# A change to a kernel

A Trainium2 kernel in Tile. Each change is traced through the code before it is run; then its result is given, and at the end why.

## The inputs

From the reference program:

~~~python
D_MODEL = 1024
BATCH = 1
SEQ = 256
DEPTH = 4
DEC_BATCH = 8
DEC_SEQ = 1
PAST_LEN = 2048
PAGE_SIZE = 128
N_MIXERS = 3
N_POOL_LAYERS = (DEPTH + 2) // 3
N_GDN_LAYERS = (DEPTH + 1) // 3
N_RET_LAYERS = DEPTH // 3
POOL_WINDOWS = (2, 4, 8, 16)
N_POOL_GROUPS = len(POOL_WINDOWS)
POOL_GROUP = D_MODEL // N_POOL_GROUPS
POOL_BUF = max(POOL_WINDOWS) - 1
GDN_HEADS = 8
GDN_DK = D_MODEL // GDN_HEADS
GDN_DV = D_MODEL // GDN_HEADS
GDN_CONV = 4
GDN_CONV_CH = GDN_HEADS * (2 * GDN_DK + GDN_DV)
GDN_IN = GDN_CONV_CH + GDN_HEADS * GDN_DV + 2 * GDN_HEADS
RET_HEADS = 8
RET_DK = D_MODEL // RET_HEADS
RET_DV = 2 * RET_DK
RET_IN = 2 * RET_HEADS * RET_DK + 2 * RET_HEADS * RET_DV
ROPE_BASE = 10000.0
D_FF = -(-8 * D_MODEL // (3 * 256)) * 256
CHUNK = 64
DN_ALPHA = (2 * DEPTH) ** 0.25
DN_BETA = (8 * DEPTH) ** -0.25
LN_EPS = 1e-5
RMS_EPS = 1e-6
kernel_name = 'hybrid_pool_gdn_retention_decode_step'
F32 = jnp.float32
~~~

The reference program's inputs, by name, type and shape:

~~~text
x_prompt: float32 [1, 256, 1024]
x_sample: float32 [8, 1, 1024]
state_pool: float32 [2, 8, 15, 1024]
state_gdn_conv: float32 [1, 8, 3, 3072]
state_gdn: float32 [1, 8, 8, 128, 128]
state_ret: float32 [1, 8, 8, 128, 256]
pool_w: float32 [2, 4, 256, 256]
pool_scale: float32 [2, 1024]
gdn_w_in: float32 [1, 1024, 4112]
gdn_conv_w: float32 [1, 4, 3072]
gdn_a_log: float32 [1, 8]
gdn_dt_bias: float32 [1, 8]
gdn_norm_g: float32 [1, 128]
gdn_w_out: float32 [1, 1024, 1024]
ret_w_in: float32 [1, 1024, 6144]
ret_w_out: float32 [1, 2048, 1024]
ffn_w13: float32 [4, 1024, 5632]
ffn_w2: float32 [4, 2816, 1024]
ln_g: float32 [4, 2, 1024]
ln_b: float32 [4, 2, 1024]
~~~

## The kernel

This version passes the check below. Parts that the changes do not touch are left out, as marked.

~~~python
import math
from contextlib import ExitStack
import numpy as np
import concourse.bass as bass
import concourse.tile as tile
from concourse import mybir
from concourse.bass import ds
from concourse._compat import with_exitstack
F32 = mybir.dt.float32
F32R = mybir.dt.float32r
AF = mybir.ActivationFunctionType
ALU = mybir.AluOpType
ADD, SUB, MUL, MAX, MIN, POW = ALU.add, ALU.subtract, ALU.mult, ALU.max, ALU.min, ALU.pow
AX = mybir.AxisListType
P = 128
TP = 256
NB = 8
T = TP + NB
KB = 8
DEPTH = 4
FB = 22
H = 8
ALPHA = (2 * DEPTH) ** 0.25
LN_EPS = 1e-5
RMS_EPS = 1e-6
DK = 128
# ... lines 27 to 29 left out
GS = 8
# ... lines 31 to 43 left out
VL, VN = {}, 0
# ... lines 45 to 47 left out
def make_consts():
# ... lines 49 to 80 left out
    sc = DK ** -0.5
    rope[:, 0], rope[:, 1], rope[:, 2], rope[:, 3] = cos2, sin2, cos2 * sc, sin2 * sc
    dec = np.zeros((H, P, 384))
# ... lines 84 to 91 left out
def body(ctx: ExitStack, tc: tile.TileContext, ap):
    nc = tc.nc
    V, S, G, PE = nc.vector, nc.scalar, nc.gpsimd, nc.tensor
    pers = ctx.enter_context(tc.tile_pool(name="pers", bufs=1))
    wp = ctx.enter_context(tc.tile_pool(name="wp", bufs=3))
    lnp = ctx.enter_context(tc.tile_pool(name="lnp", bufs=1))
    pmm = ctx.enter_context(tc.tile_pool(name="pmm", bufs=4, space=bass.MemoryType.PSUM))
    psm = ctx.enter_context(tc.tile_pool(name="psm", bufs=4, space=bass.MemoryType.PSUM))
    drp = ctx.enter_context(tc.tile_pool(name="drp", bufs=2, space=bass.MemoryType.DRAM))
# ... lines 101 to 103 left out
    xh = pers.tile([P, KB, T], F32R, name="xh")
    xl = pers.tile([P, KB, T], F32R, name="xl")
# ... lines 106 to 110 left out
    def W(name, i, n=1):
        o, _ = VL[name]
        return vec[:, o + i:o + i + n]
    ident, U, neg, ones, o1024, o256 = (C(n) for n in ("ident", "u", "neg", "ones", "o1024", "o256"))
    mhalf = pers.tile([P, 24], F32, name="mhalf")
# ... lines 116 to 126 left out
    def nm(s):
        uid[0] += 1
        return f"{s}_{uid[0]}"
    def mm_ps():
        return pmm.tile([P, T + 2], F32, tag="mm", name=nm("mm"))
    def sm_ps(shape):
        return psm.tile(shape, F32, tag="sm", name=nm("sm"))
# ... lines 134 to 142 left out
        raw = wp.tile([P, CW], F32, tag="raw", name=nm("raw"))
# ... lines 144 to 151 left out
    def proj2(src, rh, rl):
        n = rh.shape[2]
        hl = chunk(src)
        p0, p1 = mm_ps(), mm_ps()
        for k in range(KB):
            for e, ps in enumerate((p0, p1)):
                mm3(ps[:, :n], hl[k // 4], (k % 4) * 256 + e * 128, 128, rh[:, k], rl[:, k], k == 0, k == KB - 1)
        return p0, p1
    class LN:
        def __init__(self, idx, defer):
# ... lines 162 to 164 left out
            self.s1 = lnp.tile([P, T], F32, tag="s1", name=nm("s1"))
            self.s2 = lnp.tile([P, T], F32, tag="s2", name=nm("s2"))
            if defer:
                self.zh = pers.tile([P, KB, T + 2], F32R, tag="xz", name=nm("zh"), bufs=2)
                self.zl = pers.tile([P, KB, T + 2], F32R, tag="xz", name=nm("zl"), bufs=2)
# ... lines 170 to 173 left out
        def centre(self, m):
# ... lines 175 to 179 left out
            sq = lnp.tile([P, T], F32, tag="sq", name=nm("sq"), bufs=2)
# ... lines 181 to 203 left out
        def stats(self):
# ... lines 205 to 218 left out
            V.scalar_tensor_tensor(r, t, 1.5, r, ADD, MUL)
            V.tensor_tensor(mr, mr, r, MUL)
            self.r, self.mr = r, mr
            self.ng = lnp.tile([P, KB], F32, tag="ng", name=nm("ng"))
            G.tensor_scalar(self.ng, W("lng", self.idx * 8, 8), -1.0, None, MUL)
        def apply(self, m, split=True):
            u = lnp.tile([P, T], F32, tag="u", name=nm("u"), bufs=2)
            S.activation(u, self.mr, AF.Identity, scale=self.ng[:, m:m + 1], bias=W("lnb", self.idx * 8 + m))
            y = lnp.tile([P, T], F32, tag="y", name=nm("y"), bufs=2)
            V.scalar_tensor_tensor(y, self.d[:, m], self.g(m), self.r, MUL, MUL)
            G.tensor_tensor(x[:, m], y, u, ADD)
            if split:
                S.copy(xh[:, m], x[:, m])
                V.tensor_tensor(xl[:, m], x[:, m], xh[:, m].bitcast(F32), SUB)
        def unfold(self, ps, out, n=P):
            wc = lnp.tile([P, 2], F32, tag="wc", name=nm("wc"), bufs=2)
            S.activation(wc[:n], ps[:n, T:T + 2], AF.Copy)
            V.tensor_scalar(wc[:n, 0:1], wc[:n, 0:1], -1.0, None, MUL)
            u = lnp.tile([P, T], F32, tag="u", name=nm("u"), bufs=2)
            S.activation(u[:n], self.mr[:n], AF.Identity, scale=wc[:n, 0:1], bias=wc[:n, 1:2])
            V.tensor_tensor(out, ps[:n, 0:T], self.r[:n], MUL)
            G.tensor_tensor(out, out, u[:n], ADD)
    def resid(ln, m, ps):
        V.scalar_tensor_tensor(ln.d[:, m], x[:, m], ALPHA, ps, MUL, ADD)
        ln.block(m)
    def ffn(l, pln):
        with tc.tile_pool(name=f"ffn{l}", bufs=1) as fp:
            gh = fp.tile([P, FB, T], F32R, name=nm("gh"))
            gl = fp.tile([P, FB, T], F32R, name=nm("gl"))
            def evac(j, pa, pb):
                s = fp.tile([P, T], F32, tag="s", name=nm("s"), bufs=2)
                S.activation(s, pa, AF.Silu)
                V.tensor_tensor(s, s, pb, MUL)
                S.copy(gh[:, j], s)
                V.tensor_tensor(gl[:, j], s, gh[:, j].bitcast(F32), SUB)
            for j in range(FB):
                if j < ND:
                    pss = proj2(ap["w13"][l, j], pln.zh, pln.zl)
                    if j == 0:
                        pln.stats()
                    ab = [fp.tile([P, T], F32, tag="ab", name=nm("ab"), bufs=4) for _ in range(2)]
                    for e in range(2):
                        pln.unfold(pss[e], ab[e])
                    evac(j, *ab)
                    for m in range(KB * j // ND, KB * (j + 1) // ND):
                        pln.apply(m)
                else:
                    pa, pb = proj2(ap["w13"][l, j], xh, xl)
# ... lines 267 to 280 left out
            if not ln.defer:
                ln.stats()
                for m in range(KB):
                    ln.apply(m, split=False)
# ... lines 285 to 287 left out
    def pool_layer(l, j, _):
        with tc.tile_pool(name=f"pool{l}", bufs=1) as pp:
            st = pp.tile([P, KB, NB, 15], F32, name=nm("st"))
            nc.scalar.dma_start(st, ap["pst"][j])
# ... lines 292 to 294 left out
            ss = pp.tile([P, KB, NB], F32, name=nm("ss"))
            for g in range(4):
                win = 2 << g
                b0 = 2 * g
                V.tensor_reduce(ss[:, b0:b0 + 2], st[:, b0:b0 + 2, :, 16 - win:15], AX.X, ADD)
# ... lines 300 to 305 left out
            for g in range(4):
# ... lines 307 to 309 left out
                src = xb
                for i in range(g + 1):
                    sh = 1 << i
                    dst = pp.tile([P, 2, T], F32, tag=f"s{'g' if g == 3 else ''}", name=nm("sw"), bufs=2)
                    E.tensor_tensor(dst[:, :, sh:TP], src[:, :, sh:TP], src[:, :, 0:TP - sh], ADD)
                    S.copy(dst[:, :, 0:sh], src[:, :, 0:sh])
                    src = dst
                V.tensor_tensor(dst[:, :, TP:T], ss[:, b0:b0 + 2], xb[:, :, TP:T], ADD)
                V.tensor_tensor(dst[:, :, 0:16], dst[:, :, 0:16], co[:, b0:b0 + 2], MUL)
                V.scalar_tensor_tensor(dst, dst, 1.0 / (2 << g), xb, MUL, SUB)
                S.copy(ph[:, b0:b0 + 2], dst)
                V.tensor_tensor(pl[:, b0:b0 + 2], dst, ph[:, b0:b0 + 2].bitcast(F32), SUB)
                S.mul(ax[:, b0:b0 + 2], xb, ALPHA)
                for e in range(2):
                    ps = mm_ps()
                    for kk in range(2):
                        mm3(ps[:, 0:T], hl[g // 2], (g % 2) * 512 + kk * 256 + e * 128, 128, ph[:, b0 + kk], pl[:, b0 + kk], kk == 0, kk == 1)
                    m = b0 + e
                    V.scalar_tensor_tensor(ln.d[:, m], ps[:, 0:T], W("psc", j * 8 + m), ax[:, m], MUL, ADD)
                    ln.block(m)
            npt = pp.tile([P, KB, NB, 15], F32, name=nm("npt"))
            G.tensor_copy(npt[:, :, :, 0:14], st[:, :, :, 1:15])
            G.tensor_copy(npt[:, :, :, 14], x[:, :, TP:T])
            nc.scalar.dma_start(ap["pool_s"][j], npt)
            npp = pp.tile([P, KB, 15], F32, name=nm("npp"))
            G.tensor_copy(npp, x[:, :, TP - 15:TP])
            nc.scalar.dma_start(ap["pool_p"][j], npp)
            return ln
    def out_proj2(src, nk, o, ln, ms):
        hl = chunk(src)
        pss = [mm_ps() for _ in ms]
        for k in range(nk):
            for e, ps in enumerate(pss):
                t = k * len(ms) + e
# ... lines 344 to 357 stand in the diff
        nc.scalar.dma_start(wba, ap["gba"])
        cs = gp.tile([P, 24, 3, NB], F32, name="cs")
        nc.scalar.dma_start(cs, ap["gcs"])
        lev = gp.tile([P, 7, P], F32, name="lev")
        nc.scalar.dma_start(lev, ap["lev"])
        kd = [gp.tile([P, NB * 40], F32, name=f"kd{i}") for i in range(2)]
        for t in kd:
            G.memset(t, 0.0)
        pre = gp.tile([P, 24, NB], F32, name="pre")
        ptmp = gp.tile([P, 24, NB], F32, name="ptmp")
        cw = vec[:, VL["cw"][0]:VL["cw"][0] + 96].rearrange("p (b j) -> p b j", j=4)
        for j in range(3):
            dst = pre if j == 0 else ptmp
            G.tensor_tensor(dst, cs[:, :, j], cw[:, :, j:j + 1].to_broadcast([P, 24, NB]), MUL)
            if j:
                G.tensor_tensor(pre, pre, ptmp, ADD)
        cvp = gp.tile([P, 24, 3], F32, name="cvp")
        for j in range(2):
            G.tensor_copy(cs[:, :, j], cs[:, :, j + 1])
        def conv(ps, blk, dst):
            w = lambda j: W("cw", blk * 4 + j)
            S.activation(dst[:, 0:TP], ps[:, 0:TP], AF.Copy, scale=w(3))
            V.scalar_tensor_tensor(dst[:, TP:T], ps[:, TP:T], w(3), pre[:, blk], MUL, ADD)
            for j in (2, 1, 0):
                o = 3 - j
                V.scalar_tensor_tensor(dst[:, o:TP], ps[:, 0:TP - o], w(j), dst[:, o:TP], MUL, ADD)
# ... lines 384 to 406 stand in the diff
            mm3(psb[:16], (bh, bl), k * 16, 16, pln.zh[:, k], pln.zl[:, k], k == 0, k == KB - 1)
        pln.stats()
        baf = gp.tile([16, T], F32, tag="ab", name="baf", bufs=2)
        pln.unfold(psb, baf, 16)
        pst = sm_ps([P, 3, 16])
        ba = gp.tile([P, 3, 16], F32, name="ba")
        V.memset(ba, 0.0)
        for t in range(3):
            n = P if t < 2 else NB
            PE.transpose(pst[:n, t], baf[:, t * P:t * P + n], ident[:16, :16])
        V.tensor_copy(ba[:, 0:2], pst[:, 0:2])
        V.tensor_copy(ba[:NB, 2], pst[:NB, 2])
        bc = lambda a: a.unsqueeze(1).to_broadcast([P, 3, 8])
        def gt(name):
            return gp.tile([P, 3, 8], F32, name=name)
        g, s, s2, po = (gt(n) for n in ("g", "gs", "gs2", "gpo"))
        ex = gp.tile([P, 3, 16], F32, name="ex")
        rc = gp.tile([P, 3, 16], F32, name="rc")
        beta, e = rc[:, :, 0:8], ex[:, :, 8:16]
        G.tensor_tensor(g, ba[:, :, 8:16], bc(W("dtb", 0, 8)), ADD)
        G.tensor_scalar(ex[:, :, 0:8], ba[:, :, 0:8], -1.0, None, MUL)
        V.scalar_tensor_tensor(e, g, -1.0, g, MUL, MIN)
        S.activation(ex, ex, AF.Exp)
        G.tensor_scalar(rc[:, :, 0:8], ex[:, :, 0:8], 1.0, None, ADD)
        G.tensor_scalar(rc[:, :, 8:16], e, 2.0, None, ADD)
        V.reciprocal(rc, rc)
        G.tensor_tensor(s, rc[:, :, 8:16], e, MUL)
        G.tensor_tensor(s2, s, s, MUL)
        G.tensor_scalar(po, s2, 1.0 / 15, 1.0 / 13, MUL, ADD)
        for c in (11, 9, 7, 5, 3, 1):
            G.tensor_tensor(po, po, s2, MUL)
            G.tensor_scalar(po, po, 1.0 / c, None, ADD)
# ... lines 439 to 441 left out
        G.tensor_tensor(g, po, g, ADD)
        ea = gp.tile([P, 8], F32, name="ea")
# ... lines 444 to 446 left out
        psg = sm_ps([P, 4, 8])
        for t in range(2):
            PE.matmul(psg[:, t], U, g[:, t], start=True, stop=True)
            PE.matmul(psg[:, 2 + t], ones, g[:, t], start=True, stop=True)
        gc = gp.tile([P, 2, 8], F32, name="gc")
        V.tensor_copy(gc, psg[:, 0:2])
        dec = pers.tile([P, 8, 2, P], F32, tag="d", name="dec")
        for hh in range(4):
            pr = sm_ps([P, 2, 2, P])
            for h in range(2):
                for c in range(2):
                    hd = 2 * hh + h
                    PE.transpose(pr[:, h, c], gc[:, c, hd:hd + 1].to_broadcast([P, P]), ident)
                    V.scalar_tensor_tensor(dec[:, hd, c], pr[:, h, c], gc[:, c, hd:hd + 1], neg, SUB, MIN)
            S.activation(dec[:, 2 * hh:2 * hh + 2], dec[:, 2 * hh:2 * hh + 2], AF.Exp)
        egc, egk = gt("egc"), gt("egk")
        egl = gp.tile([P, 8], F32, name="egl")
        V.tensor_tensor(egk[:, 0:2], psg[:, 2:4], gc, SUB)
        S.activation(egk[:, 0:2], egk[:, 0:2], AF.Exp)
        S.activation(egl, psg[:, 3], AF.Exp)
        S.activation(egc[:, 0:2], gc, AF.Exp)
        S.activation(egc[:NB, 2], g[:NB, 2], AF.Exp)
        zb = gp.tile([P, 1], F32, name="zb")
        V.tensor_scalar(zb, dec[:, 7, 1, 127:128], 0.0, None, MUL)
        gdg = gp.tile([NB, NB, 8], F32, name="gdg")
        V.tensor_tensor(gdg, egc[:NB, 2].unsqueeze(1).to_broadcast([NB, NB, 8]),
                        ident[:NB, :NB].unsqueeze(2).to_broadcast([NB, NB, 8]), MUL)
        pse = sm_ps([P, NB, 8])
        PE.matmul(pse.rearrange("p b h -> p (b h)"), ones[:NB], gdg.rearrange("p b h -> p (b h)"), start=True, stop=True)
# ... lines 476 to 584 stand in the diff
                return lm
            lm = level(0)
# ... lines 587 to 628 stand in the diff
            yield
            ps1 = sm_ps([P, 2, P])
# ... lines 631 to 636 stand in the diff
                PE.matmul(pv1[:, h], nwk[:, h], s1[:, h], start=False, stop=True)
            S.copy(v1, pv1)
            yield
            po_ = sm_ps([P, 2, 2, P])
            for h in range(2):
                PE.matmul(po_[:, h, 0], at[:, h, 0], u0[:, h], start=True, stop=True)
            for h in range(2):
# ... lines 644 to 706 stand in the diff
            out_proj2(ap["gwo"][c], KB, lambda k: (oht[0][:, k], oht[1][:, k]), ln, (2 * c, 2 * c + 1))
        return ln
    def ret_layer(l, pln):
        rp = ctx2.enter_context(tc.tile_pool(name="ret", bufs=1))
        rope = rp.tile([P, 4, T], F32, name="rope")
        nc.scalar.dma_start(rope, ap["rope"])
        qd = [rp.tile([P, NB * 8], F32, name=f"qd{i}") for i in range(2)]
        for t in qd:
            G.memset(t, 0.0)
        zeta = C("zeta").rearrange("p (c h) -> p c h", c=2)
        oht = {}
        def qkv(h):
            pss = proj2(ap["rwi"][3 * h], *((pln.zh, pln.zl) if h == 0 else (xh, xl)))
            if h == 0:
                pln.stats()
                for q in range(2):
                    ab = rp.tile([P, T], F32, tag="ab", name=nm("ab"), bufs=2)
                    pln.unfold(pss[q], ab)
                    pss = pss[:q] + (ab,) + pss[q + 1:]
                for m in range(4):
                    pln.apply(m)
            qk = rp.tile([P, 2, T], F32, tag="qk", name=nm("qk"), bufs=2)
            for q in range(2):
                sw = rp.tile([P, T], F32, tag="sw", name=nm("sw"), bufs=2)
                S.copy(sw[0:64], pss[q][64:128, 0:T])
                S.copy(sw[64:128], pss[q][0:64, 0:T])
                V.tensor_tensor(qk[:, q], pss[q][:, 0:T], rope[:, 2 * q], MUL)
                G.tensor_tensor(sw, sw, rope[:, 2 * q + 1], MUL)
                V.tensor_tensor(qk[:, q], qk[:, q], sw, ADD)
            pvs = proj2(ap["rwi"][3 * h + 1], *((pln.zh, pln.zl) if h == 0 else (xh, xl)))
            vt = rp.tile([P, 2, T], F32, tag="vt", name=nm("vt"), bufs=2)
            for e in range(2):
                if h == 0:
                    pln.unfold(pvs[e], vt[:, e])
                else:
                    S.copy(vt[:, e], pvs[e][:, 0:T])
            if h == 0:
                for m in range(4, KB):
                    pln.apply(m)
            return qk, vt
        def chain(h, qk, vt):
# ... lines 748 to 750 left out
            st = rp.tile([P, NB, 256], F32, tag="st", name=nm("st"), bufs=2)
            nc.scalar.dma_start(st, ap["rst"][h])
            psc = sm_ps([P, 384])
            PE.matmul(psc[:, 0:TP], qk[:, 1, 0:P], qk[:, 0, 0:TP], start=True, stop=True)
            PE.matmul(psc[:, TP:384], qk[:, 1, P:TP], qk[:, 0, P:TP], start=True, stop=True)
            pt = rp.tile([P, 384], F32, tag="pt", name=nm("pt"), bufs=2)
            V.tensor_tensor(pt, psc, dt, MUL)
            pv = sm_ps([P, 2, 256])
            for c in range(2):
                for e in range(2):
                    PE.transpose(pv[:, c, e * P:(e + 1) * P], vt[:, e, c * P:(c + 1) * P], ident)
            v = rp.tile([P, 2, 256], F32, tag="v", name=nm("v"), bufs=2)
            S.copy(v, pv)
            pk = sm_ps([P, 2, P])
            for c in range(2):
                PE.transpose(pk[:, c], qk[:, 1, c * P:(c + 1) * P], ident)
            kz = rp.tile([P, 2, P], F32, tag="kz", name=nm("kz"), bufs=2)
            V.tensor_tensor(kz, pk, zeta[:, :, h:h + 1].to_broadcast([P, 2, P]), MUL)
            po = sm_ps([P, 2, 256])
            PE.matmul(po[:, 0], pt[:, 0:P], v[:, 0], start=True, stop=True)
            PE.matmul(po[:, 1], pt[:, P:TP], v[:, 0], start=True, stop=False)
            PE.matmul(po[:, 1], pt[:, TP:384], v[:, 1], start=False, stop=True)
            pst = sm_ps([P, 256])
# ... lines 774 to 776 left out
            S.copy(sp, pst)
            nc.sync.dma_start(ap["ret_p"][h], sp)
            pvs = sm_ps([P, 256])
            for e in range(2):
                PE.transpose(pvs[:NB, e * P:(e + 1) * P], vt[:, e, TP:T], ident)
            vs = rp.tile([NB, 256], F32, tag="vs", name=nm("vs"), bufs=2)
            S.copy(vs, pvs[:NB])
            qp = rp.tile([P, NB], F32, tag="qp", name=nm("qp"), bufs=2)
            V.tensor_tensor(qp, qk[:, 0, TP:T], qk[:, 1, TP:T], MUL)
            pqd = sm_ps([P, 1])
            PE.matmul(pqd[:NB], qp, ones[:, 0:1], start=True, stop=True)
            qs = rp.tile([NB, 1], F32, tag="qs", name=nm("qs"), bufs=2)
            V.tensor_copy(qs, pqd[:NB])
            qdt = qd[h % 2]
            V.tensor_scalar(qdt[:, ds(0, NB, 9)], qk[:, 0, TP:T], gam, None, MUL)
            pos = sm_ps([P, 256])
            for b in range(NB):
                PE.matmul(pos[:NB], qdt[:, b * 8:(b + 1) * 8], st[:, b], start=(b == 0), stop=(b == NB - 1))
            os_ = rp.tile([NB, 256], F32, tag="os", name=nm("os"), bufs=5)
            V.scalar_tensor_tensor(os_, vs, qs, pos[:NB], MUL, ADD)
            vd = drp.tile([NB, 256], F32, tag="vd", name=nm("vd"))
            nc.scalar.dma_start(vd, vs)
            S.mul(st, st, gam)
            for half in range(2):
                vbc = rp.tile([P, 4, 256], F32, tag="vbc", name=nm("vbc"), bufs=1)
                nc.scalar.dma_start(vbc, vd[4 * half:4 * half + 4].rearrange("b e -> (b e)").partition_broadcast(P).rearrange("p (b e) -> p b e", b=4))
                for b in range(4):
                    bb = 4 * half + b
                    V.scalar_tensor_tensor(st[:, bb], vbc[:, b], qk[:, 1, TP + bb:TP + bb + 1], st[:, bb], MUL, ADD)
            nc.sync.dma_start(ap["ret_s"][h], st)
            mv = rp.tile([P, 3, 2], F32, tag="mv", name=nm("mv"), bufs=2)
            V.memset(mv[:, 2], 1.0)
            for t in range(3):
                n = P if t < 2 else NB
                bs = rp.tile([P, 6], F32, tag="bs", name=nm("bs"), bufs=3)
                V.bn_stats(bs[:n], po[:, t] if t < 2 else os_)
                V.bn_aggr(mv[:n, t], bs[:n])
            rr = rp.tile([P, 3], F32, tag="rr", name=nm("rr"), bufs=2)
            G.tensor_scalar(rr, mv[:, :, 1], LN_EPS, None, ADD)
            G.tensor_tensor(rr, rr, mhalf[:, 0:3], POW)
            on = rp.tile([P, 2, 256], F32, tag="on", name=nm("on"), bufs=5)
            ons = os_
            for t in range(2):
                V.tensor_scalar(on[:, t], po[:, t], mv[:, t, 0:1], rr[:, t:t + 1], SUB, MUL)
            V.tensor_scalar(ons, os_, mv[:NB, 2, 0:1], rr[:NB, 2:3], SUB, MUL)
            return on, ons
        def fin(h, on, ons):
            pss = proj2(ap["rwi"][3 * h + 2], xh, xl)
            if not oht:
                for n in ("h", "l"):
                    oht[n] = pers.tile([P, H, T], F32R, tag="xz", name="ro" + n, bufs=2), rp.tile([P, H, T], F32R, name="rq" + n)
            for e in range(2):
                sz = rp.tile([P, T], F32, tag="sz", name=nm("sz"), bufs=2)
                S.activation(sz, pss[e][:, 0:T], AF.Silu)
                pt = sm_ps([P, T])
                for c in range(2):
                    PE.transpose(pt[:, c * P:(c + 1) * P], on[:, c, e * P:(e + 1) * P], ident)
                PE.transpose(pt[:, TP:T], ons[:, e * P:(e + 1) * P], ident[:NB, :NB])
                V.tensor_tensor(sz, sz, pt, MUL)
                oh, ol = rot(2 * h + e)
                S.copy(oh, sz)
                V.tensor_tensor(ol, sz, oh.bitcast(F32), SUB)
        def rot(k):
            return oht["h"][k // 8][:, k % 8], oht["l"][k // 8][:, k % 8]
        res = {}
# ... lines 842 to 908 left out
def unpack(r):
# ... lines 910 to 914 left out
    gp = np.asarray(r["gdn_p"])[None, None]
    gs = np.asarray(r["gdn_s"]).transpose(2, 0, 1, 3)[None]
    rp = np.asarray(r["ret_p"])[None, None]
    rs = np.asarray(r["ret_s"]).transpose(2, 0, 1, 3)[None]
# ... lines 919 to 935 left out
~~~

## The check

Each version is built for the chip and then run in the instruction-level simulator with its race detector on. The run must end, and the outputs must be finite and agree with the reference within bounds. A version can fail by a data race, a semaphore race, a deadlock, NaN or inf, wrong values, a read of memory that it has not written, or a refusal by the build. The simulator fills memory that was never written with NaN and refuses most reads of bytes that still belong to an earlier tile. Tile gives a tile its slot at its first write; tiles of one tag take their slots in the order in which the code first writes them, while other ready work may be reordered; a deadlock over slots is found when the kernel is built.

## Change 1, to the kernel above

~~~diff
--- before.py
+++ after.py
@@ -344,14 +344,11 @@
                 mm3(ps[:, 0:T], hl[t // 8], (t % 8) * 128, 128, *o(k), k == 0, k == nk - 1)
         for m, ps in zip(ms, pss):
             resid(ln, m, ps[:, 0:T])
-    def interleave(a, b, n):
+    def turns(*gens):
+        gens = list(gens)
         done = object()
-        ra = True
-        while ra or n > 0:
-            if ra:
-                ra = next(a, done) is not done
-            if n > 0:
-                n = n - 1 if next(b, done) is not done else 0
+        while gens:
+            gens = [g for g in gens if next(g, done) is not done]
     def gdn_layer(l, pln):
         gp = ctx2.enter_context(tc.tile_pool(name="gdn", bufs=1))
         wba = gp.tile([P, 128], F32, name="wba")
@@ -384,23 +381,22 @@
             S.copy(cvp[:, blk], ps[:, TP - 3:TP])
             S.copy(cs[:, blk, 2], ps[:, TP:T])
             S.activation(dst, dst, AF.Silu, bias=zb)
-        def qkv(p):
-            qk = gp.tile([P, 2, 2, T], F32, tag="qk", name=nm("qk"), bufs=2)
-            vt = gp.tile([P, 2, T], F32, tag="vt", name=nm("vt"), bufs=2)
-            for kind in range(3):
-                dfr = p == 0 and kind < 2
-                pss = proj2(ap["gwi"][4 * p + kind], *((pln.zh, pln.zl) if dfr else (xh, xl)))
-                for h in range(2):
-                    dst = vt[:, h] if kind == 2 else qk[:, h, 1 - kind]
-                    src = pss[h]
-                    if dfr:
-                        src = gp.tile([P, T], F32, tag="ab", name=nm("ab"), bufs=2)
-                        pln.unfold(pss[h], src)
-                    conv(src, kind * 8 + 2 * p + h, dst)
+        kt = gp.tile([P, H, T], F32, name="kt")
+        qt, vt = {}, {}
+        def proj(kind, p, dfr=False):
+            if kind == 1:
+                dst = [kt[:, 2 * p + h] for h in range(2)]
+            else:
+                t = gp.tile([P, 2, T], F32, tag=f"qv{kind}", name=nm("qv"), bufs=2)
+                (qt, None, vt)[kind][p] = t
+                dst = [t[:, h] for h in range(2)]
+            pss = proj2(ap["gwi"][4 * p + kind], *((pln.zh, pln.zl) if dfr else (xh, xl)))
+            for h in range(2):
+                src = pss[h]
                 if dfr:
-                    for m in range(4 * kind, 4 * kind + 4):
-                        pln.apply(m)
-            return qk, vt
+                    src = gp.tile([P, T], F32, tag="ab", name=nm("ab"), bufs=2)
+                    pln.unfold(pss[h], src)
+                conv(src, kind * 8 + 2 * p + h, dst[h])
         bh, bl = split(wba, 128, gp, "ba")
         psb = mm_ps()
         for k in range(KB):
@@ -476,109 +472,51 @@
         egs = gp.tile([P, NB, 8], F32, name="egs")
         V.tensor_copy(egs, pse)
         oht = []
-        def chain(p, qk, vt):
+        hc = [(h, c) for h in range(2) for c in range(2)]
+        idb = ident.unsqueeze(1).unsqueeze(1).to_broadcast([P, 2, 2, P])
+        rks, rqs, brs, kgs, kbs, vbs, ats, tts, oss, oos = ({} for _ in range(10))
+        later = []
+        def tile4(tag, bufs=1):
+            return gp.tile([P, 2, 2, P], F32, tag=tag, name=nm(tag), bufs=bufs)
+        def ct(tag, bufs=2):
+            return gp.tile([P, 2, 3], F32, tag=tag, name=nm(tag), bufs=bufs)
+        def hsl(a, p):
+            return a[:, :, 2 * p:2 * p + 2].rearrange("p t h -> p h t")
+        def lengths(src, tag):
+            pk, pks = sm_ps([P, 2, 2, P]), sm_ps([P, 2, P])
+            ssq = ct(tag, 4)
+            V.memset(ssq[:, :, 2], 1.0)
+            for h in range(2):
+                for c in range(2):
+                    PE.transpose(pk[:, h, c], src[h][:, c * P:(c + 1) * P], ident)
+            for h in range(2):
+                PE.transpose(pks[:NB, h], src[h][:, TP:T], ident)
+            for h in range(2):
+                jk = gp.tile([P, P], F32, tag="junk", name=nm("junk"), bufs=2)
+                for c in range(2):
+                    S.activation(jk, pk[:, h, c], AF.Square, accum_out=ssq[:, h, c:c + 1])
+                S.activation(jk[:NB], pks[:NB, h], AF.Square, accum_out=ssq[:NB, h, 2:3])
+            G.tensor_scalar(ssq, ssq, RMS_EPS, None, ADD)
+            G.tensor_tensor(ssq, ssq, mhalf[:, 0:6].rearrange("p (a b) -> p a b", a=2), POW)
+            return ssq
+        def inverse(p):
             h0 = 2 * p
-            def tile4(tag, bufs=1):
-                return gp.tile([P, 2, 2, P], F32, tag=tag, name=nm(tag), bufs=bufs)
-            def ct(tag):
-                return gp.tile([P, 2, 3], F32, tag=tag, name=nm(tag), bufs=2)
-            hsl = lambda a: a[:, :, h0:h0 + 2].rearrange("p t h -> p h t")
-            rs = []
-            pks = sm_ps([P, 2, 2, P])
-            for q in range(2):
-                pk = sm_ps([P, 2, 2, P])
-                ssq = ct(f"ss{q}")
-                V.memset(ssq[:, :, 2], 1.0)
-                for h in range(2):
-                    for c in range(2):
-                        PE.transpose(pk[:, h, c], qk[:, h, q, c * P:(c + 1) * P], ident)
-                    PE.transpose(pks[:NB, q, h], qk[:, h, q, TP:T], ident)
-                for h in range(2):
-                    jk = gp.tile([P, P], F32, tag="junk", name=nm("junk"), bufs=2)
-                    for c in range(2):
-                        S.activation(jk, pk[:, h, c], AF.Square, accum_out=ssq[:, h, c:c + 1])
-                    S.activation(jk[:NB], pks[:NB, q, h], AF.Square, accum_out=ssq[:NB, h, 2:3])
-                G.tensor_scalar(ssq, ssq, RMS_EPS, None, ADD)
-                G.tensor_tensor(ssq, ssq, mhalf[:, 0:6].rearrange("p (a b) -> p a b", a=2), POW)
-                rs.append(ssq)
-                if q == 0:
-                    rk = ssq
-                    br, skg, skb = ct("br"), ct("skg"), ct("skb")
-                    V.tensor_tensor(br, rk, hsl(beta), MUL)
-                    V.tensor_tensor(skg[:, :, 0:2], rk[:, :, 0:2], hsl(egk)[:, :, 0:2], MUL)
-                    V.tensor_tensor(skb[:, :, 0:2], br[:, :, 0:2], hsl(egc)[:, :, 0:2], MUL)
-                    kg = tile4("kg", 2)
-                    kb1 = lnp.tile([P, 2, P], F32, tag="sq", name=nm("kb1"), bufs=2)
-                    V.tensor_tensor(kg, pk, skg[:, :, 0:2].unsqueeze(3).to_broadcast([P, 2, 2, P]), MUL)
-                    for h in range(2):
-                        S.mul(kb1[:, h], pk[:, h, 1], skb[:, h, 1:2])
-            rk, rq = rs
-            pv = sm_ps([P, 2, 2, P])
-            for h in range(2):
-                for c in range(2):
-                    PE.transpose(pv[:, h, c], vt[:, h, c * P:(c + 1) * P], ident)
-            vb = tile4("vb", 2)
-            V.tensor_tensor(vb, pv, hsl(beta)[:, :, 0:2].unsqueeze(3).to_broadcast([P, 2, 2, P]), MUL)
+            rk = rks[p] = lengths([kt[:, h0 + h] for h in range(2)], "rk")
+            br = brs[p] = ct("br", 4)
+            G.tensor_tensor(br, rk, hsl(beta, p), MUL)
             yield
-            lt, at = tile4("lt", 2), tile4("at", 2)
+            lt = tile4("lt", 2)
             pr = sm_ps([P, 2, 2, P])
-            for h in range(2):
-                for c in range(2):
-                    PE.transpose(pr[:, h, c], br[:, h, c:c + 1].to_broadcast([P, P]), ident)
+            for h, c in hc:
+                PE.transpose(pr[:, h, c], br[:, h, c:c + 1].to_broadcast([P, P]), ident)
             V.tensor_tensor(lt, dec[:, h0:h0 + 2], pr, MUL)
-            for h in range(2):
-                pkk = sm_ps([P, 2, 2, P])
-                for c in range(2):
-                    PE.matmul(pkk[:, c], qk[:, h, 0, c * P:(c + 1) * P], qk[:, h, :, c * P:(c + 1) * P], start=True, stop=True)
-                for c in range(2):
-                    rj = rk[:, h, c:c + 1]
-                    V.scalar_tensor_tensor(lt[:, h, c], pkk[:, c, 0], rj, lt[:, h, c], MUL, MUL)
-                    V.scalar_tensor_tensor(at[:, h, c], pkk[:, c, 1], rj, dec[:, h0 + h, c], MUL, MUL)
+            pkk = sm_ps([P, 2, 2, P])
+            for h, c in hc:
+                kc = kt[:, h0 + h, c * P:(c + 1) * P]
+                PE.matmul(pkk[:, h, c], kc, kc, start=True, stop=True)
+            for h, c in hc:
+                V.scalar_tensor_tensor(lt[:, h, c], pkk[:, h, c], rk[:, h, c:c + 1], lt[:, h, c], MUL, MUL)
             yield
-            os_ = gp.tile([NB, 2, P], F32, tag="os", name=nm("os"), bufs=4)
-            pvs = sm_ps([P, 2, P])
-            pqd = sm_ps([P, 2])
-            qp = gp.tile([P, 2, NB], F32, tag="qp", name=nm("qp"), bufs=2)
-            V.tensor_tensor(qp, qk[:, :, 0, TP:T], qk[:, :, 1, TP:T], MUL)
-            for h in range(2):
-                PE.transpose(pvs[:NB, h], vt[:, h, TP:T], ident)
-            for h in range(2):
-                PE.matmul(pqd[:NB, h:h + 1], qp[:, h], ones[:, 0:1], start=True, stop=True)
-            vs = gp.tile([NB, 2, P], F32, tag="vs", name=nm("vs"), bufs=1)
-            S.copy(vs, pvs[:NB])
-            sc = gp.tile([NB, 2, 2], F32, tag="sc", name=nm("sc"), bufs=2)
-            V.scalar_tensor_tensor(sc[:, :, 0], egc[:NB, 2, h0:h0 + 2], -1.0, rk[:NB, :, 2], MUL, MUL)
-            V.tensor_tensor(sc[:, :, 1], pqd[:NB], rk[:NB, :, 2], MUL)
-            vn = gp.tile([NB, 2, P], F32, tag="vn", name=nm("vn"), bufs=1)
-            ks = gp.tile([P, 2, NB], F32, tag="ks", name=nm("ks"), bufs=2)
-            V.tensor_copy(ks, qk[:, :, 0, TP:T])
-            vd = drp.tile([2, NB, P], F32, tag="vd", name=nm("vd"))
-            for h in range(2):
-                yield
-                hd = h0 + h
-                st = gp.tile([P, NB, P], F32, tag="st", name=nm("st"), bufs=2)
-                nc.scalar.dma_start(st, ap["gst"][hd])
-                kdt = kd[h]
-                V.tensor_copy(kdt[:, ds(0, NB, 41)], qk[:, h, 0, TP:T])
-                V.tensor_copy(kdt[:, ds(32, NB, 41)], qk[:, h, 1, TP:T])
-                pss = sm_ps([P, P])
-                for b in range(NB):
-                    PE.matmul(pss[:40], kdt[:, b * 40:(b + 1) * 40], st[:, b], start=(b == 0), stop=(b == NB - 1))
-                V.scalar_tensor_tensor(vn[:, h], pss[:NB], sc[:, h, 0:1], vs[:, h], MUL, ADD)
-                V.tensor_scalar(vn[:, h], vn[:, h], beta[:NB, 2, hd:hd + 1], None, MUL)
-                V.tensor_scalar(os_[:, h], pss[32:32 + NB], egc[:NB, 2, hd:hd + 1], None, MUL)
-                V.scalar_tensor_tensor(os_[:, h], vn[:, h], sc[:, h, 1:2], os_[:, h], MUL, ADD)
-                V.tensor_scalar(vs[:, h], vn[:, h], rk[:NB, h, 2:3], None, MUL)
-                nc.scalar.dma_start(vd[h], vs[:, h])
-                vbc = gp.tile([P, NB, P], F32, tag="vbc", name=nm("vbc"), bufs=1)
-                nc.scalar.dma_start(vbc, vd[h].rearrange("b e -> (b e)").partition_broadcast(P).rearrange("p (b e) -> p b e", b=NB))
-                G.tensor_tensor(st, st, egs[:, :, hd:hd + 1].to_broadcast([P, NB, P]), MUL)
-                for b in range(NB):
-                    V.scalar_tensor_tensor(st[:, b], vbc[:, b], ks[:, h, b:b + 1], st[:, b], MUL, ADD)
-                nc.sync.dma_start(ap["gdn_s"][hd], st)
-            yield
-            hc = [(h, c) for h in range(2) for c in range(2)]
-            idb = ident.unsqueeze(1).unsqueeze(1).to_broadcast([P, 2, 2, P])
             def level(lv):
                 lm = tile4("lm", 2)
                 G.tensor_tensor(lm, lt, lev[:, lv].unsqueeze(1).unsqueeze(1).to_broadcast([P, 2, 2, P]), MUL)
@@ -587,42 +525,120 @@
             px = sm_ps([P, 2, 2, P])
             for h, c in hc:
                 PE.transpose(px[:, h, c], lm[:, h, c], ident)
-            tb, tt = tile4("tb", 2), tile4("tt", 2)
+            tb, tt = tile4("tb", 2), tile4("tt", 4)
             V.tensor_tensor(tb, px, idb, ADD)
             G.tensor_tensor(tt, lm, idb, ADD)
             for lv in range(1, 7):
+                lm = level(lv)
                 yield
-                lm = level(lv)
                 px = sm_ps([P, 2, 2, P])
                 for h, c in hc:
                     PE.matmul(px[:, h, c], lm[:, h, c], tb[:, h, c], start=True, stop=True)
                 xs = tile4("xs", 2)
                 S.copy(xs, px)
+                yield
                 py = sm_ps([P, 2, 2, P])
                 if lv < 6:
                     for h, c in hc:
                         PE.matmul(py[:, h, c], tt[:, h, c], xs[:, h, c], start=True, stop=True)
-                    ntb = tile4("tb", 2)
-                    V.tensor_tensor(ntb, py, tb, ADD)
-                    tb = ntb
+                    V.tensor_tensor(tb, py, tb, ADD)
+                    yield
                     pz = sm_ps([P, 2, 2, P])
                     for h, c in hc:
                         PE.transpose(pz[:, h, c], tb[:, h, c], ident)
-                    tt = tile4("tt", 2)
                     S.copy(tt, pz)
                 else:
                     for h, c in hc:
                         PE.matmul(py[:, h, c], xs[:, h, c], tt[:, h, c], start=True, stop=True)
-                    ntt = tile4("tt", 2)
-                    V.tensor_tensor(ntt, py, tt, ADD)
-                    tt = ntt
+                    V.tensor_tensor(tt, py, tt, ADD)
+            tts[p] = tt
+        def operands(p):
+            h0 = 2 * p
+            q, v, rk, br = qt[p], vt[p], rks[p], brs[p]
+            skg, skb = ct("skg"), ct("skb")
+            G.tensor_tensor(skg[:, :, 0:2], rk[:, :, 0:2], hsl(egk, p)[:, :, 0:2], MUL)
+            G.tensor_tensor(skb[:, :, 0:2], br[:, :, 0:2], hsl(egc, p)[:, :, 0:2], MUL)
+            pk = sm_ps([P, 2, 2, P])
+            for h, c in hc:
+                PE.transpose(pk[:, h, c], kt[:, h0 + h, c * P:(c + 1) * P], ident)
+            kg = kgs[p] = tile4("kg", 2)
+            kb = kbs[p] = lnp.tile([P, 2, P], F32, tag="sq", name=nm("kb1"), bufs=2)
+            V.tensor_tensor(kg, pk, skg[:, :, 0:2].unsqueeze(3).to_broadcast([P, 2, 2, P]), MUL)
+            for h in range(2):
+                S.mul(kb[:, h], pk[:, h, 1], skb[:, h, 1:2])
             yield
-            t2 = lambda tag: lnp.tile([P, 2, P], F32, tag=tag, name=nm(tag))
+            pv = sm_ps([P, 2, 2, P])
+            for h, c in hc:
+                PE.transpose(pv[:, h, c], v[:, h, c * P:(c + 1) * P], ident)
+            vb = vbs[p] = tile4("vb", 2)
+            V.tensor_tensor(vb, pv, hsl(beta, p)[:, :, 0:2].unsqueeze(3).to_broadcast([P, 2, 2, P]), MUL)
+            yield
+            at = ats[p] = tile4("at", 2)
+            pqk = sm_ps([P, 2, 2, P])
+            for h, c in hc:
+                PE.matmul(pqk[:, h, c], kt[:, h0 + h, c * P:(c + 1) * P], q[:, h, c * P:(c + 1) * P], start=True, stop=True)
+            for h, c in hc:
+                V.scalar_tensor_tensor(at[:, h, c], pqk[:, h, c], rk[:, h, c:c + 1], dec[:, h0 + h, c], MUL, MUL)
+            yield
+            rqs[p] = lengths([q[:, h] for h in range(2)], "rq")
+        def sample(p):
+            h0 = 2 * p
+            q, v, rk = qt[p], vt[p], rks[p]
+            os_ = oss[p] = gp.tile([NB, 2, P], F32, tag="os", name=nm("os"), bufs=4)
+            st = pers.tile([P, 2, NB, P], F32, tag="xz", name=nm("st"), bufs=2)
+            nc.scalar.dma_start(st, ap["gst"][h0:h0 + 2].rearrange("h d b e -> d h b e"))
+            pvs = sm_ps([P, 2, P])
+            pqd = sm_ps([P, 2])
+            qp = gp.tile([P, 2, NB], F32, tag="qp", name=nm("qp"), bufs=2)
+            V.tensor_tensor(qp, kt[:, h0:h0 + 2, TP:T], q[:, :, TP:T], MUL)
+            for h in range(2):
+                PE.transpose(pvs[:NB, h], v[:, h, TP:T], ident)
+            for h in range(2):
+                PE.matmul(pqd[:NB, h:h + 1], qp[:, h], ones[:, 0:1], start=True, stop=True)
+            vs = gp.tile([NB, 2, P], F32, tag="vs", name=nm("vs"), bufs=1)
+            S.copy(vs, pvs[:NB])
+            sc = gp.tile([NB, 2, 2], F32, tag="sc", name=nm("sc"), bufs=2)
+            V.scalar_tensor_tensor(sc[:, :, 0], egc[:NB, 2, h0:h0 + 2], -1.0, rk[:NB, :, 2], MUL, MUL)
+            V.tensor_tensor(sc[:, :, 1], pqd[:NB], rk[:NB, :, 2], MUL)
+            vn = gp.tile([NB, 2, P], F32, tag="vn", name=nm("vn"), bufs=1)
+            vd = drp.tile([2, NB, P], F32, tag="vd", name=nm("vd"))
+            for h in range(2):
+                yield
+                hd = h0 + h
+                kdt = kd[h]
+                G.tensor_copy(kdt[:, ds(0, NB, 41)], kt[:, hd, TP:T])
+                G.tensor_copy(kdt[:, ds(32, NB, 41)], q[:, h, TP:T])
+                pss = sm_ps([P, P])
+                for b in range(NB):
+                    PE.matmul(pss[:40], kdt[:, b * 40:(b + 1) * 40], st[:, h, b], start=(b == 0), stop=(b == NB - 1))
+                V.scalar_tensor_tensor(vn[:, h], pss[:NB], sc[:, h, 0:1], vs[:, h], MUL, ADD)
+                V.tensor_scalar(vn[:, h], vn[:, h], beta[:NB, 2, hd:hd + 1], None, MUL)
+                V.tensor_scalar(os_[:, h], pss[32:32 + NB], egc[:NB, 2, hd:hd + 1], None, MUL)
+                V.scalar_tensor_tensor(os_[:, h], vn[:, h], sc[:, h, 1:2], os_[:, h], MUL, ADD)
+                V.tensor_scalar(vs[:, h], vn[:, h], rk[:NB, h, 2:3], None, MUL)
+                nc.scalar.dma_start(vd[h], vs[:, h])
+                later.append((hd, st[:, h], vd[h]))
+        def updates():
+            while later:
+                hd, st, vd = later.pop(0)
+                vbc = gp.tile([P, NB, P], F32, tag="vbc", name=nm("vbc"), bufs=1)
+                nc.scalar.dma_start(vbc, vd.rearrange("b e -> (b e)").partition_broadcast(P).rearrange("p (b e) -> p b e", b=NB))
+                G.tensor_tensor(st, st, egs[:, :, hd:hd + 1].to_broadcast([P, NB, P]), MUL)
+                for b in range(NB):
+                    V.scalar_tensor_tensor(st[:, b], vbc[:, b], kt[:, hd, TP + b:TP + b + 1], st[:, b], MUL, ADD)
+                nc.sync.dma_start(ap["gdn_s"][hd], st)
+        def outputs(p):
+            h0 = 2 * p
+            q, tt, vb, at, kg, kb = qt[p], tts[p], vbs[p], ats[p], kgs[p], kbs[p]
+            if p % 2 == 0:
+                t2 = lambda tag: lnp.tile([P, 2, P], F32, tag=tag, name=nm(tag))
+            else:
+                t2 = lambda tag: gp.tile([P, 2, P], F32, tag="ab" if tag[0] == "s" else "odd" + tag, name=nm(tag), bufs=2 if tag[0] == "s" else 1)
             pu = sm_ps([P, 4, P])
             for h in range(2):
                 PE.matmul(pu[:, h], tt[:, h, 0], vb[:, h, 0], start=True, stop=True)
             for h in range(2):
-                PE.matmul(pu[:, 2 + h], kb1[:, h], tt[:, h, 1], start=True, stop=True)
+                PE.matmul(pu[:, 2 + h], kb[:, h], tt[:, h, 1], start=True, stop=True)
             u0, nwk, s1, v1 = t2("s1"), t2("s2"), t2("c"), t2("t")
             S.copy(u0, pu[:, 0:2])
             V.tensor_scalar(nwk, pu[:, 2:4], -1.0, None, MUL)
@@ -631,6 +647,7 @@
             for h in range(2):
                 PE.matmul(ps1[:, h], kg[:, h, 0], u0[:, h], start=True, stop=True)
             V.tensor_copy(s1, ps1)
+            yield
             pv1 = sm_ps([P, 2, P])
             for h in range(2):
                 PE.matmul(pv1[:, h], tt[:, h, 1], vb[:, h, 1], start=True, stop=False)
@@ -644,63 +661,88 @@
                 PE.matmul(po_[:, h, 1], at[:, h, 1], v1[:, h], start=True, stop=True)
             pob = sm_ps([P, 4, P])
             for h in range(2):
-                PE.matmul(pob[:, h], qk[:, h, 1, P:2 * P], s1[:, h], start=True, stop=True)
+                PE.matmul(pob[:, h], q[:, h, P:2 * P], s1[:, h], start=True, stop=True)
             for h in range(2):
                 PE.matmul(pob[:, 2 + h], kg[:, h, 1], v1[:, h], start=True, stop=True)
-            yield
-            o = tile4("o", 4)
+            o = oos[p] = tile4("o", 4)
             S.copy(o, po_)
             sn = t2("vv")
             for h in range(2):
                 V.scalar_tensor_tensor(o[:, h, 1], pob[:, h], egc[:, 1, h0 + h:h0 + h + 1], o[:, h, 1], MUL, ADD)
+            for h in range(2):
                 V.scalar_tensor_tensor(sn[:, h], s1[:, h], egl[:, h0 + h:h0 + h + 1], pob[:, 2 + h], MUL, ADD)
             nc.sync.dma_start(ap["gdn_p"][h0:h0 + 2].rearrange("h d e -> d h e"), sn)
             yield
+            os_, rq = oss[p], rqs[p]
             ms = ct("ms")
             V.memset(ms[:, :, 2], 1.0)
-            osq = tile4("xs", 2)
-            S.activation(osq, o, AF.Square)
-            V.tensor_reduce(ms[:, :, 0:2], osq, AX.X, ADD)
             for h in range(2):
                 jk = gp.tile([P, P], F32, tag="junk", name=nm("junk"), bufs=2)
+                for c in range(2):
+                    S.activation(jk, o[:, h, c], AF.Square, accum_out=ms[:, h, c:c + 1])
                 S.activation(jk[:NB], os_[:, h], AF.Square, accum_out=ms[:NB, h, 2:3])
             c2 = ct("c2")
-            V.tensor_tensor(c2, rq, rq, MUL)
-            V.tensor_tensor(ms, ms, c2, MUL)
-            V.tensor_scalar(ms, ms, 1.0 / (DK * P), RMS_EPS, MUL, ADD)
+            G.tensor_tensor(c2, rq, rq, MUL)
+            G.tensor_tensor(ms, ms, c2, MUL)
+            G.tensor_scalar(ms, ms, 1.0 / (DK * P), RMS_EPS, MUL, ADD)
             rr = ct("rr")
             G.tensor_tensor(rr, ms, mhalf[:, 0:6].rearrange("p (a b) -> p a b", a=2), POW)
-            V.scalar_tensor_tensor(rr, rr, DK ** -0.5, rq, MUL, MUL)
+            G.tensor_tensor(rr, rr, rq, MUL)
+            G.tensor_scalar(rr, rr, DK ** -0.5, None, MUL)
             V.tensor_tensor(o, o, rr[:, :, 0:2].unsqueeze(3).to_broadcast([P, 2, 2, P]), MUL)
             V.tensor_tensor(os_, os_, rr[:NB, :, 2].unsqueeze(2).to_broadcast([NB, 2, P]), MUL)
-            res[p] = o, os_
-        def fin(p, on, ons):
-            pss = proj2(ap["gwi"][4 * p + 3], xh, xl)
+        def finish(p):
+            h0 = 2 * p
+            o, os_ = oos[p], oss[p]
             if not oht:
                 oht.append(pers.tile([P, H, T], F32R, tag="xz", name="oh", bufs=2))
                 oht.append(pers.tile([P, H, T], F32R, tag="xz", name="ol", bufs=2))
             oh, ol = oht
             for h in range(2):
-                sz = lnp.tile([P, T], F32, tag=("u", "y")[h], name=nm("sz"), bufs=2)
-                S.activation(sz, pss[h][:, 0:T], AF.Silu)
                 pt = sm_ps([P, T])
                 for c in range(2):
-                    PE.transpose(pt[:, c * P:(c + 1) * P], on[:, h, c], ident)
-                PE.transpose(pt[:, TP:T], ons[:, h], ident[:NB, :NB])
+                    PE.transpose(pt[:, c * P:(c + 1) * P], o[:, h, c], ident)
+                PE.transpose(pt[:, TP:T], os_[:, h], ident[:NB, :NB])
+                sz = szs[h0 + h]
                 V.scalar_tensor_tensor(sz, pt, W("ng", 0), sz, MUL, MUL)
-                S.copy(oh[:, 2 * p + h], sz)
-                V.tensor_tensor(ol[:, 2 * p + h], sz, oh[:, 2 * p + h].bitcast(F32), SUB)
-        res = {}
-        prev = iter(())
+                S.copy(oh[:, h0 + h], sz)
+                V.tensor_tensor(ol[:, h0 + h], sz, oh[:, h0 + h].bitcast(F32), SUB)
+        szs = {}
+        def gate(p):
+            pss = proj2(ap["gwi"][4 * p + 3], xh, xl)
+            for h in range(2):
+                sz = szs[2 * p + h] = lnp.tile([P, T], F32, tag=("u", "y")[h], name=nm("sz"), bufs=2)
+                S.activation(sz, pss[h][:, 0:T], AF.Silu)
         for p in range(4):
-            cur = chain(p, *qkv(p))
-            interleave(prev, cur, GS)
-            prev = cur
-        interleave(prev, iter(()), 99)
+            proj(1, p, p < 3)
+            if p < 3:
+                for m in range(KB * p // 3, KB * (p + 1) // 3):
+                    pln.apply(m)
+        def seq(*gens):
+            for g in gens:
+                yield from g
+        turns(inverse(0), inverse(1))
+        for p in range(2):
+            proj(0, p)
+            proj(2, p)
+        gate(0)
+        gate(1)
+        turns(inverse(2), inverse(3), seq(operands(0), sample(0), operands(1), sample(1), outputs(0), outputs(1)))
+        for p in range(2, 4):
+            proj(0, p)
+            proj(2, p)
+        updates()
+        gate(2)
+        gate(3)
+        turns(seq(operands(2), sample(2)), seq(operands(3), sample(3)))
+        updates()
+        finish(0)
+        finish(1)
+        turns(outputs(2), outputs(3))
+        finish(2)
+        finish(3)
         nc.sync.dma_start(ap["conv_p"], cvp)
         nc.sync.dma_start(ap["conv_s"], cs)
-        for p in range(4):
-            fin(p, *res[p])
         ln = LN(l * 2, True)
         tc.keep_in_program_order(S.preload_act_table_set("natural_log_exp_and_others"))
         for c in range(4):
~~~

### Trace

1. Hunks in order.
- `interleave` becomes `turns(*gens)`.
- `qkv` becomes `proj(kind, p, dfr)`, with persistent `kt` [P,8,T], tags `qv0`/`qv2` at bufs=2, and `ab`.
- The first half of `chain` becomes `lengths`, `inverse`, `operands`, `sample`, `updates`. The tags `rk`, `rq`, `br` and `tt` have 4 slots. `tb` and `tt` are updated in place. `st` moves to tag `xz`.
- The second half becomes `outputs`, with `ab`/`odd*` tiles for odd p.
- `fin` becomes `finish` and `gate`, with `szs` on tags `u`/`y`, and a new driver follows.

2. Is `interleave` still called? In `ret_layer`, the printed `chain` has no `yield` and ends in `return on, ons`, so it is no generator. Its driver is left out, and nothing printed calls the old name.

3. Deferred projections. `proj(1, p, p < 3)` applies m in 0..1, 2..4 and 5..7. All eight are applied before `proj(1, 3)` reads `xh, xl`. While p<3 the operands are `zh, zl`, and `unfold` takes columns T:T+2 of its own PSUM tile, so any weight chunk works. Each `ab` tile is read in `conv` by the Copy, the V operations and the two tail copies. The final Silu, with `bias=zb`, reads only `dst`. Closed.

4. `kt` is written by `conv` at index 2p+h. `inverse(0)` reads 0..1, and `sample(3)` reads 6..7 at TP:T. All four `proj(1,...)` precede the first `turns`. `(qt, None, vt)[kind][p] = t` is reached only for kinds 0 and 2. qt[0], qt[1] are last read in `outputs(0)`, `outputs(1)`, before `proj(0, 2)` is traced, so two slots serve.

5. `inverse` algebra. `br = rk*beta`, `lt = dec*pr`, then times `pkk` and `rk`: the earlier product. For lv 1..5: px = lm^T tb, xs, py = tt^T xs, tb += py, and tt = tb^T through `pz`. For lv 6: tt += xs^T tt. Overwriting `tb` or `tt` adds write-after-read edges against the matmuls, which dependency tracking carries. `pkk` fills 4x128 fp32 = 2048 B, one bank. Each of its start=True matmuls is complete by itself, and the Trainium skill's page "PSUM — Partial Sum Buffer" says that such a start clears bits, not data. Closed.

6. Tag `lm`, bufs=2. First writes run: inverse(0) level 0 (#1), inverse(0) level 1 (#2), inverse(1) level 0 (#3), inverse(1) level 1 (#4). #2 is read only after the yield, later in the code than #4's write. Does #4 block? #3 is freed by its transpose and `tt` add. Even if #4 waited for #2, the level-1 `px` of inverse(0) needs nothing from #4. At level 2 (#5, #6), #2 and #4 have had their readers. No cycle.

7. Values held across phases. `tt` has 4 tiles for 4 pairs. `rk`, `rq`, `br`, `os` and `o` have four each. `kg`, `vb`, `at` and lnp `sq` have two, and pairs 0 and 1 end in `outputs(0)`, `outputs(1)` before `operands(2)`. `outputs(2)` and `outputs(3)` interleave on disjoint tags: lnp `s1,s2,c,t,vv` against `ab` x2, `oddc`, `oddt`, `oddvv`. Each `t2` tile fits: 256 elements against T=264 in `ab`.

8. Tag `xz`, bufs=2: zh, zl, st0, st1, st2, st3, oh, ol. The last `zh` readers are `psb` and the deferred projections, all before st0. `updates()` reads and stores st0, st1 before `sample(2)`; the second call does so for st2, st3 before `finish(0)` writes oh. A state tile needs 2*8*128*4 = 8192 B, while the slot needs 8*266*4 = 8512 B. `vd` is written and read in the same alternation. Closed.

9. Tags `vs` and `vn` have bufs=1, yet `sample(2)` and `sample(3)` take turns. `S.copy(vs, pvs[:NB])` of sample(3) must wait until vs2 is finished, whose readers are traced later. Cycle?
- sm first writes of the two samples' own tiles: pvs2, pqd2, pvs3, pqd3, pss2(h0), pss3(h0), pss2(h1), pss3(h1).
- pvs3 stays held. pqd3 drains into `sc`, which has two slots. pss2(h0) drains with vs2. pss3(h0) is held for vs3 and vn3.
- That is two held slots of four, so pss2(h1) gets one. It drains, vs2 goes to `vd` and frees, and then vs3 and vn3 proceed.
- `kd[0]` is rewritten for sample(3) only after pss2(h0)'s matmuls; sample(2) h1 uses `kd[1]`.
It costs overlap, but there is no cycle.

10. Tags `u`/`y`, bufs=2. Gates 0 and 1 fill both slots of each tag and stay live until `finish(0)`, `finish(1)`. `gate(2)`'s Silu, traced earlier than `finish(0)`, needs a slot that `finish(0)` frees. Cycle?
- `finish(0)` needs o0 and os0, both complete; an sm slot behind those of samples 2 and 3; and the xz slots behind `updates()`. None of these reads a `gate(2)` result.
- PSUM tag `mm`: gates 2 and 3 hold 2+2 = 4 tiles. The next `mm` user is `out_proj2`, after `finish(3)`. Samples, outputs and finishes use only `sm`.
- `finish(0)` can therefore be scheduled ahead of the blocked Silu, being other ready work. Its last readers, `S.copy(oh[:, h0 + h], sz)` and the `ol` subtraction, free the slots. `gate(3)` follows `finish(1)` likewise.
- No later `u` or `y` tile is needed by `finish(0)`. No cycle, though this rests on reordering past a blocked write.

11. Other sm tiles across yields: `px`, `py`, `pz`, `pk`, `pv`, `pqk`, `pu`, `ps1` and `pv1` all have their drains traced before the next yield. `po_` and `pob` drain into `o` and `sn` with no yield between. Closed.

12. Engine legality. The operations moved to G are `br`, `skg`, `skb`, the `kdt` copies, `c2`, `ms` and `rr`. All read SBUF, such as rk, br, beta, egk, egc, kt, q, rq, o statistics. None touches PSUM, which the Trainium skill's page "GPSIMD Engine Reference" forbids. `ds(0, NB, 41)` ends at 287 and `ds(32, NB, 41)` at 319, inside 320 columns.

13. Unwritten bytes. `egc` and `egk` hold only NB rows (or none) in column 2, and `operands` slices 0:2. `ssq` and `ms` have column 2 set to 1.0 in full, then NB rows overwritten. `sample` reads `egc[:NB, 2, ...]`, which is written. `kdt` columns outside the diagonals keep the memset zeros. Closed.

14. Values at the end. `ms` sums the squares of `o` through `accum_out` per (h,c), equal to the old Square plus reduce. `rr*rq*DK**-0.5` is split over two operations. `updates` uses raw `kt` columns where `ks` was a copy, with vs = vn*rk. The matmuls on `st[:, h, b]` precede the decay written by G, ordered as a write after read.

15. Space, large terms: kt +8448, qk to qv0 -4224, gp `st` -8192, tt +4096, odd tiles +3072. That nets +3200 B, plus small columns. The base total cannot be formed because pool lines are left out.

16. No step yields a fault. The riskiest new access is `gate(2)`'s write of `szs` while gates 0 and 1 hold both `u` and `y` slots. It closes because `finish(0)` uses only `sm` and `xz` tiles, which `updates()` and the samples free without it; `vs` at bufs=1 closes on the four sm slots. Residual risks are a build refusal over slots or space. The forecast is a pass.

Verdict before the run: it passes the check (chance of passing: 71 in 100).

### Result

The version passed the check.

## Why change 1 passed

A near version deadlocked:

~~~text
DeadlockException: Deadlock detected!
Tile ng_1241_8605 (needed by I-8606, InstTensorScalarPtr from kernel.py::223) is waiting for a slot of tag 'ng' of pool 'lnp' (bufs=1); all of that tag's slots are held by ng_939_6172.
Tile st_814_5434 (needed by I-5435, InstDMACopy from kernel.py::589) is waiting for a slot of tag 'xz' of pool 'pers' (bufs=2); all of that tag's slots are held by oh_4700, ol_4701.
Tile vs_832_5482 (needed by I-5483, InstTensorCopy from kernel.py::599) is waiting for a slot of tag 'vs' of pool 'gdn' (bufs=1); all of that tag's slots are held by vs_818_5444.
[cut]
~~~

From that version to this one:

~~~diff
--- before.py
+++ after.py
@@ -475,5 +475,5 @@
         hc = [(h, c) for h in range(2) for c in range(2)]
         idb = ident.unsqueeze(1).unsqueeze(1).to_broadcast([P, 2, 2, P])
-        rks, rqs, brs, kgs, kbs, vbs, ats, tts, oss = ({} for _ in range(9))
+        rks, rqs, brs, kgs, kbs, vbs, ats, tts, oss, oos = ({} for _ in range(10))
         later = []
         def tile4(tag, bufs=1):
@@ -665,5 +665,5 @@
             for h in range(2):
                 PE.matmul(pob[:, 2 + h], kg[:, h, 1], v1[:, h], start=True, stop=True)
-            o = tile4("o", 4)
+            o = oos[p] = tile4("o", 4)
             S.copy(o, po_)
             sn = t2("vv")
@@ -692,5 +692,7 @@
             V.tensor_tensor(o, o, rr[:, :, 0:2].unsqueeze(3).to_broadcast([P, 2, 2, P]), MUL)
             V.tensor_tensor(os_, os_, rr[:NB, :, 2].unsqueeze(2).to_broadcast([NB, 2, P]), MUL)
-            yield
+        def finish(p):
+            h0 = 2 * p
+            o, os_ = oos[p], oss[p]
             if not oht:
                 oht.append(pers.tile([P, H, T], F32R, tag="xz", name="oh", bufs=2))
@@ -733,6 +735,11 @@
         gate(2)
         gate(3)
-        turns(seq(operands(2), sample(2), outputs(2)), seq(operands(3), sample(3), outputs(3)))
+        turns(seq(operands(2), sample(2)), seq(operands(3), sample(3)))
         updates()
+        finish(0)
+        finish(1)
+        turns(outputs(2), outputs(3))
+        finish(2)
+        finish(3)
         nc.sync.dma_start(ap["conv_p"], cvp)
         nc.sync.dma_start(ap["conv_s"], cs)
~~~

The place where it could most easily have broken is tag `xz` (bufs=2 in `pers`). It carries `zh`/`zl`, then one `st` per pair, then `oh`/`ol`, which stay live until the `out_proj2` calls after all four finishes.

In the near version the `if not oht:` block stood at the end of `outputs`. `outputs(0)` ran in the first mixed `turns`, so `oh` and `ol` were first written before the `st` of `sample(2)`. They could not be released before `out_proj2`, which needs pairs 2 and 3, which need that `st`. The message names this: `st_814_5434` waits for `xz`, "held by oh_4700, ol_4701". That `st` is likely pair 2's. The waits on `vs` and `ng` likely follow from it.

Here the block sits in `finish(p)`, and `finish(0)` is called after `turns(seq(operands(2), sample(2)), seq(operands(3), sample(3)))` and `updates()`. Every `st` is thus first written, stored to `gdn_s` and released before `oh` needs a slot.

The deciding rule comes from the task's statement of Tile and the message: a tag's tiles take slots at first write, in code order, and a slot frees only after its tile's last access.

On a chip. No chip run of this version is shown, and a pass in the simulator leaves that open.

The trace in hindsight. Step 8 decided it: it lists the `xz` tiles in order and puts the second `updates()` before `oh`. Step 16 ranks the `gate(2)` slots as riskier, though the near run broke on `xz`.

One false phrase, step 16: "`finish(0)` uses only `sm` and `xz` tiles". It also multiplies in place into `szs[h0 + h]` (tags `u`/`y`) and reads `o` and `os_`; only its newly taken slots are `sm` and `xz`.

The pass settles step 10's doubt about scheduling past the blocked Silu, step 9's `vs` wait and step 15's space total. Step 2 rested on the left-out `ret_layer` driver, step 15 on left-out pools.

To carry over. When a change puts tiles of different lifetimes under one tag, list their first writes in code order across the generators. Where tiles held to the end of the layer fill all of that tag's slots, as `oh` and `ol` do here, check that they are first written after every shorter-lived tile of the tag that their release depends on.
